# A change to a kernel

A Trainium2 kernel in Tile. Each change is traced through the code before it is run; then its result is given, and at the end why.

## The inputs

From the reference program:

~~~python
D_MODEL = 1024
BATCH = 1
SEQ = 1024
DEPTH = 2
DEC_BATCH = 1
DEC_SEQ = 32
PAST_LEN = 256
CHUNK = 64
N_MIXERS = 2
N_SGU_LAYERS = (DEPTH + 1) // 2
N_POOL_LAYERS = DEPTH // 2
D_SGU = 2 * D_MODEL
SGU_GROUPS = 8
SGU_GROUP_DIM = D_SGU // SGU_GROUPS
SGU_LEN = 128
POOL_WINDOWS = (2, 4, 8, 16)
POOL_GROUPS = len(POOL_WINDOWS)
POOL_GROUP_DIM = D_MODEL // POOL_GROUPS
POOL_MAX_W = max(POOL_WINDOWS)
POOL_STATE = POOL_MAX_W - 1
D_FF = 4 * D_MODEL
N_MOD = 6
EPS = 1e-6
kernel_name = "hybrid_sgu_pool_stream_encoder_step"
_drawn_inputs = setup_inputs
def setup_inputs(seed: int = 0) -> dict:
    key = jax.random.key(seed)
    ks = jax.random.split(key, 20)
    f32 = jnp.float32
    nrm = lambda k, shape, s=1.0: (jax.random.normal(k, shape, f32) * s)
    return {
        "x_prompt": nrm(ks[0], (BATCH, SEQ, D_MODEL)),
        "x_sample": nrm(ks[1], (DEC_BATCH, DEC_SEQ, D_MODEL)),
        "cache_pool": nrm(ks[2], (N_POOL_LAYERS, DEC_BATCH, POOL_STATE, D_MODEL)),
        "c_prompt": nrm(ks[3], (BATCH, D_MODEL)),
        "c_sample": nrm(ks[4], (DEC_BATCH, D_MODEL)),
        "g_norm": 1.0 + nrm(ks[5], (DEPTH, 4, D_MODEL), 0.05),
        "w_ada": nrm(ks[6], (DEPTH, D_MODEL, N_MOD * D_MODEL), 0.5 * D_MODEL ** -0.5),
        "b_ada": nrm(ks[7], (DEPTH, N_MOD * D_MODEL), 0.02),
        "sgu_w_in": nrm(ks[8], (N_SGU_LAYERS, D_MODEL, 2 * D_SGU), D_MODEL ** -0.5),
        "sgu_g_v": 1.0 + nrm(ks[9], (N_SGU_LAYERS, D_SGU), 0.05),
        "sgu_w_s": nrm(ks[10], (N_SGU_LAYERS, SGU_GROUPS, SGU_LEN, SGU_LEN), SGU_LEN ** -0.5),
        "sgu_b_s": 1.0 + nrm(ks[11], (N_SGU_LAYERS, SGU_GROUPS, SGU_LEN), 0.1),
        "sgu_w_out": nrm(ks[12], (N_SGU_LAYERS, D_SGU, D_MODEL), D_SGU ** -0.5),
        "pool_w_grp": nrm(ks[13], (N_POOL_LAYERS, POOL_GROUPS, POOL_GROUP_DIM, POOL_GROUP_DIM), POOL_GROUP_DIM ** -0.5),
        "pool_scale": 1.0 + nrm(ks[14], (N_POOL_LAYERS, D_MODEL), 0.1),
        "ffn_w_up": nrm(ks[15], (DEPTH, D_MODEL, D_FF), D_MODEL ** -0.5),
        "ffn_w_down": nrm(ks[16], (DEPTH, D_FF, D_MODEL), D_FF ** -0.5),
    }
def setup_inputs(seed=0):
    import zlib
    import numpy as np
    out = dict(_drawn_inputs(seed))
    spreads = {}
    factors = {}
    for name, (base, spread) in spreads.items():
        noise = np.random.default_rng([zlib.crc32(name.encode()), seed]).standard_normal(out[name].shape)
        drawn = base * np.exp(spread * noise) if base else spread * noise
        out[name] = __import__('jax').numpy.asarray(drawn.astype(out[name].dtype))
    for name, factor in factors.items():
        out[name] = (out[name] * factor).astype(out[name].dtype)
    return out
~~~

## The kernel

This version passes the check below. Parts that the changes do not touch are left out, as marked.

~~~python
from collections import deque
from contextlib import ExitStack
import concourse.bass as bass
import concourse.tile as tile
from concourse import mybir
from concourse.masks import make_identity
from concourse._compat import with_exitstack
F32 = mybir.dt.float32
F32R = mybir.dt.float32r
AF = mybir.ActivationFunctionType
ALU = mybir.AluOpType
AX = mybir.AxisListType
P = 128
D = 1024
KB = D // P
SEQ = 1024
DEC = 32
SGU = 2048
FF = 4096
EPS = 1e-6
HALO = 16
NV = 2
TILES = [(0, 384, 0), (384, 384, 0), (768, 256, DEC)]
NT = len(TILES)
W_SLOTS = 16
RAW_SLOTS = 3
WINDOWS = (2, 4, 8, 16)
# ... lines 28 to 53 left out
):
# ... lines 55 to 57 left out
    time = {"pe": 0.0, "dve": 0.0}
    def tick(us):
        time["pe"] += us
        time["dve"] = max(time["dve"], time["pe"] - 4.0)
    def on_dve(op, fixed, rate):
        def run(out, *args, **kw):
            n = 1
            for k in out.shape[1:]:
                n *= k
            time["dve"] += fixed + n / rate
            return op(out, *args, **kw)
        return run
# ... lines 70 to 72 left out
    def pool(name, **kw):
        return ctx.enter_context(tc.tile_pool(name=name, bufs=1, reuse_waits="tile", **kw))
    const = pool("const")
    work = pool("work")
# ... lines 77 to 95 left out
    vecs = [
        (const if i == 1 else small).tile([P, sum(k for _, k in parts)], F32, name=f"vec{i}")
        for i, parts in enumerate(rows)
    ]
    acc = [const.tile([P, KB, HALO + n], F32, name=f"acc{t}") for t, n in enumerate(ncol)]
    xd = [dram.tile([P, KB, n], F32, name=f"xd{t}") for t, n in enumerate(ncol)]
    vd = dram.tile([SEQ + DEC, SGU], F32, name="vd")
    LAST = [(0, 0, P), (P, 0, P), (ncol[-1] - P, P - DEC, DEC)]
    xsd = dram.tile([DEC, KB, P // DEC, ncol[-1]], F32, name="xsd")
    ident = const.tile([P, P], F32, name="ident")
    make_identity(nc, ident)
    onesr = const.tile([P, P], F32R, name="ones")
    one = work.tile([P, 384], F32, tag="c", bufs=3, name="one")
# ... lines 109 to 111 left out
    squares = small.tile([P, DEC], F32, name="squares")
# ... lines 113 to 119 left out
    inv = small.tile([P, 16], F32, name="inv")
    epsT = small.tile([P, 1], F32, name="eps")
# ... lines 122 to 124 left out
    def A(t, kb, c0=0, w=None):
        w = ncol[t] - c0 if w is None else w
        return acc[t][:, kb, HALO + c0 : HALO + c0 + w]
    def room(part, t, name, dtype=F32):
        return work.tile([P, KB, ncol[t]], dtype, tag=f"h{part}{t}", bufs=1, name=name)
    def ps_up(name):
        return psum.tile([P, 512], F32, tag="pu", bufs=2, name=name)
    def ps_dn(name):
        return psum.tile([P, 512], F32, tag="pd", bufs=3, name=name)
    def ps_ms(name):
        return psum.tile([P, 512], F32, tag="pm", bufs=3, name=name)
    def t_m(name):
        return work.tile([P, 384], F32, tag="m", bufs=3, name=name)
    def t_c(name):
        return work.tile([P, 384], F32, tag="c", bufs=3, name=name)
    def t_st(name):
        return small.tile([P, 4], F32, tag="st", bufs=6, name=name)
    def t_x(name, shape):
        return small.tile(shape, F32, tag="x3", bufs=3, name=name)
    def t_raw(name):
        return work.tile([P, 1024], F32, tag="raw", bufs=RAW_SLOTS, name=name)
    vec_rows = [t_m(f"row{i}") for i in range(3)]
    def load_vectors(queue, i, part):
        at = sum(k for _, k in rows[i][: part.start])
        for ap, k in rows[i][part]:
            queue.dma_start(vec_rows[i][at : at + k, :P], ap)
            at += k
    csil = small.tile([P, KB, NV], F32, name="csil")
    csil32 = work.tile([P, NV, 256], F32, tag="aa", bufs=2, name="csil32").rearrange(
        "p v (k m) -> p (v k) m", m=32
    )[:, 0:KB, :]
    def turn_conditions():
        raw = vec_rows[2]
        nc.vector.memset(csil32, 0.0)
        act(out=raw[0:16, P : 2 * P], in_=raw[0:16, :P], func=AF.Silu)
        act(out=raw[0:16, 2 * P : 2 * P + 1], in_=epsT[0:16, :], func=AF.Abs_reciprocal_sqrt)
        pt = ps_ms("csilT")
        nc.tensor.transpose(pt[:, 0:16], raw[0:16, P : 2 * P], ident[0:16, 0:16])
        nc.vector.tensor_copy(csil, pt[:, 0:16].rearrange("p (v k) -> p k v", v=NV))
        nc.vector.tensor_copy(csil32[:, :, 0:NV], csil)
    def turn_vectors():
        for raw, v in zip(vec_rows, vecs):
            n = v.shape[1]
            pt = ps_ms("rowT")
            nc.tensor.transpose(pt[:, :n], raw[:n, :P], ident[:n, :n])
            nc.vector.tensor_copy(v, pt[:, :n])
# ... lines 171 to 174 left out
    def g_of(l, f):
        return gT[:, (l * 4 + f) * 8 : (l * 4 + f) * 8 + 8]
    ssx = small.tile([P, 9], F32, name="ssx")
    nc.vector.memset(ssx, 1.0)
    shift = small.tile([P, 2, 2, KB, NV], F32, name="shift")
    coef = small.tile([P, 2, 4, NV, KB], F32, name="coef")
    stream = []
    witem = {}
    def add_w(key, ap, shape):
        stream.append(("w", key, ap, shape))
    def add_ada(l, j):
        sl, q = j // 2, j % 2
        ada_last[(l, sl)] = len(stream)
        stream.append(
            (
                "ada",
                (l, sl, q),
                w_ada[l][q * 512 : (q + 1) * 512, sl * 256 : (sl + 1) * 256].rearrange(
                    "(k p) f -> p k f", p=P
                ),
                (4, 256),
            )
        )
# ... lines 198 to 211 left out
    def add_x(b):
        if b < 8:
            ap = x_prompt[0, b * P : (b + 1) * P, :]
        else:
            ap = x_sample[0]
        stream.append(("x", b, ap, None))
    def v_item(p, q):
        return (
            ("v", p, q),
            sgu_w_in[0][q * 256 : (q + 1) * 256, SGU + p * 512 : SGU + (p + 1) * 512].rearrange(
                "(k p) f -> p k f", p=P
            ),
            (2, 512),
        )
    def w_vpiece(p):
        for q in range(4):
            add_w(*v_item(p, q))
    def w_groups(n):
        gs, _ = mixes[n]
        for g in gs:
            for k in range(2):
                f = 2 * g + k
                add_w(
                    ("u", n, g, k),
                    sgu_w_in[0][:, f * P : (f + 1) * P].rearrange("(k p) f -> p k f", p=P),
                    (8, P),
                )
        for q in range(2):
            for g in gs:
                add_w(
                    ("o", n, g, q),
                    sgu_w_out[0][g * 256 : (g + 1) * 256, q * 512 : (q + 1) * 512].rearrange(
                        "(k p) d -> p k d", p=P
                    ),
                    (2, 512),
                )
    def w_chunk(n):
        l, c, _ = passes[n]
        for j in range(4):
            f = 4 * c + j
            add_w(
                ("up", n, j),
                ffn_w_up[l][:, f * P : (f + 1) * P].rearrange("(k p) f -> p k f", p=P),
                (8, P),
            )
        for q in range(4):
            add_w(
                ("dn", n, q),
                ffn_w_down[l][c * 512 : (c + 1) * 512, q * 256 : (q + 1) * 256].rearrange(
                    "(j p) d -> p j d", p=P
                ),
                (4, 256),
            )
    every = list(range(NT))
    passes = [(0, c, [t]) for t in every for c in (0, 1)]
    passes += [(0, c, every) for c in range(2, 4)]
    passes += [(0, c, [t]) for t in every for c in range(4, 8)]
    passes += [(1, c, [t]) for t in every for c in range(4)]
    passes += [(1, c, every) for c in range(4, 6)]
    passes += [(1, c, every[:-1]) for c in (6, 7)]
    passes += [(1, c, [NT - 1]) for c in (6, 7)]
    rest = []
    def some_ada(n):
        for _ in range(min(n, len(rest))):
            add, l, j = rest.pop(0)
            add(l, j)
    for q in range(4):
        if q == 0:
            add_x(0)
        for j in (8 + 2 * q, 9 + 2 * q):
            add_ada(0, j)
        add_w(*v_item(0, q))
        for b in ((1, 2), (3, 4), (), (5,))[q]:
            add_x(b)
    for j in range(8):
        add_ada(0, j)
    first_ada = len(stream)
    for b in range(6, 9):
        add_x(b)
    w_vpiece(1)
    rest += [(add_ada, 0, j) for j in range(16, 40)] + [(add_wide, 0, j) for j in range(40, 48)]
    some_ada(8)
    for p in range(2, 4):
        w_vpiece(p)
        some_ada(8)
    rest += [(add_wide, 1, j) for j in (*range(8, 16), *range(8), *range(16, 48))]
    mixes = [((0, 1), every), ((2, 3), every), ((4, 5), every[:1]), ((6, 7), every[:1])]
    mixes += [((4, 5), every[1:]), ((6, 7), every[1:])]
    for n in range(len(mixes)):
        w_groups(n)
        if n < 2:
            some_ada(8)
    for n, (l, c, tiles) in enumerate(passes):
        w_chunk(n)
        if l == 0:
            some_ada(12 if len(tiles) > 1 else 4 if c in (4, 5) and tiles == every[:1] else 0)
        elif len(tiles) > 1:
            some_ada(4)
    some_ada(99)
    worder = [s[1] for s in stream if s[0] == "w"]
    wpos = {k: i for i, k in enumerate(worder)}
    wdone = set()
    raws = {}
    loads = {}
    state = {"issued": 0, "next": 0, "raw": 0, "used": 0, "folds": 0, "early": 0}
    deferred = []
    def in_raw(k):
        kind, key = stream[k][:2]
        return kind != "x" and not (kind == "ada" and k < first_ada)
    junk = room("l", NT - 1, "xsq")
    x_room = {}
    x_rows = {}
    def x_place(b):
        if b == 0:
            x_room["x"] = room("h", 1, "x_rows0")
        elif b in (3, 6):
            x_room["x"] = room("h", NT - 1, f"x_rows{b}")
        if b == 5:
            r = work.tile([P, 1024], F32, tag="W", bufs=W_SLOTS, name="x_rows5")
            return r.rearrange("p (k n) -> p k n", n=P)
        if b == 8:
            return junk[:, :, P : 2 * P]
        at = b % 3 * D
        flat = x_room["x"].rearrange("p k n -> p (k n)")
        return flat[:, at : at + D].rearrange("p (k n) -> p k n", n=P)
    def issue():
        while state["issued"] < len(stream):
            k = state["issued"]
            kind, key, ap, shape = stream[k]
            if k < first_ada and (kind == "ada" or key == 5):
                if state["early"] == W_SLOTS // 2:
                    return
                state["early"] += 1
            if in_raw(k):
                if state["raw"] == RAW_SLOTS:
                    return
                state["raw"] += 1
                r = t_raw(f"raw{k}")
            elif kind == "x":
                r = x_place(key)
            else:
                r = work.tile([P, 1024], F32, tag="W", bufs=W_SLOTS, name=f"raw{k}")
            if kind == "x":
                nr = P if key < 8 else DEC
                i = nc.sync.dma_start(
                    r[:nr], ap.rearrange("t (k n) -> t k n", n=P)
                )
            else:
                i = nc.sync.dma_start(r.rearrange("p (a b) -> p a b", a=shape[0]), ap)
            raws[k] = r
            loads[key] = i.ins
            state["issued"] += 1
    def do_w(key, r):
        wh = work.tile([P, 1024], F32R, tag="W", bufs=W_SLOTS, name="wh_" + "_".join(map(str, key)))
        wl = work.tile([P, 1024], F32R, tag="W", bufs=W_SLOTS, name="wl_" + "_".join(map(str, key)))
        act(out=wh, in_=r, func=AF.Copy)
        witem[key] = (wh, wl)
        if key[:2] == ("v", 0):
            def low():
                tt(out=wl, in0=r, in1=wh.bitcast(F32), op=ALU.subtract)
                state["raw"] -= 1
                issue()
            late_lo.append(low)
        else:
            tt(out=wl, in0=r, in1=wh.bitcast(F32), op=ALU.subtract)
    late_lo = []
    ada_acc = {}
    def ada_finish(l, which, k0, view):
# ... lines 380 to 396 left out
    def gather(name, parts):
        pa = ps_ms(name)
        for a, x in enumerate(parts):
            n = x.shape[1] * x.shape[2]
# ... lines 401 to 411 left out
    def do_ada_pe(l, sl, q, r):
        if q == 0:
            ada_acc[0] = ps_ms(f"ada{l}_{sl}")
        pa = ada_acc[0]
        for c in range(4):
# ... lines 417 to 428 left out
        nc.vector.transpose(out=s[:, :256], in_=pa[:, :256])
        def fold():
            x = s[:, :256].rearrange("p (h a j) -> p a h j", h=2, a=4)
            pb = gather(f"adat{l}_{sl}", [x[:, a, :, 0:NV] for a in range(4)])
            ada_finish(
                l, sl // 4, 2 * (sl % 4), pb[:, : 2 * NV].rearrange("p (k v) -> p k v", v=NV)
            )
        pe_folds.append(fold)
    def do_ada(l, sl, q, r, w):
        nq = w // 128
        if q == 0:
            aas = [
                work.tile([P, 512], F32, tag="aa", bufs=2, name=f"aa{l}_{sl}_{w}_{i}")
# ... lines 442 to 444 left out
            ada_acc["tiles"] = aas
# ... lines 446 to 454 left out
        if q < nq - 1:
            return
        ns = D // w
        i = sl % ns
        which = sl // ns
        if i == 0:
            ada_acc["sums"] = small.tile([P, NV, DEC], F32, tag="sums", bufs=2, name=f"sums{l}_{which}")
        sums = ada_acc["sums"]
        for j, x in enumerate(ada_acc["tiles"]):
            time["dve"] += 0.1 + 512 / 930.0
            nc.vector.transpose(out=r[:, j * 512 : (j + 1) * 512], in_=x)
        nb = w // DEC
        time["dve"] += 0.1 + 2 * w / 930.0
        nc.vector.tensor_reduce(
            out=sums[:, :, i * nb : (i + 1) * nb],
            in_=r[:, : 2 * w].rearrange("p (v b j) -> p v b j", v=NV, j=DEC),
            op=ALU.add,
            axis=AX.X,
        )
        if i < ns - 1:
            return
        state["folds"] += 1
        def fold():
            state["folds"] -= 1
            x = sums.rearrange("p v (k a) -> p a v k", a=4)
            pa = gather(f"ada{l}_{which}", [x[:, a] for a in range(4)])
            ada_finish(l, which, 0, pa[:, : NV * KB].rearrange("p (v k) -> p k v", v=NV))
        defer(fold, fold_lag[0])
    fold_lag = [3.0]
    def defer(step, us=None):
        at = 0.0 if us is None else max(time["pe"], time["dve"]) + us
        deferred.append((at, step))
    def run_deferred(force=False):
        n = len(deferred)
        while n > 0 and (force or deferred[0][0] <= time["pe"]):
            deferred.pop(0)[1]()
            n -= 1
    def x_squares(b):
        r = x_rows[b]
        nr = P if b < 8 else DEC
        act(
            out=junk[:nr, :, :P],
            in_=r[:nr],
            func=AF.Square,
            accum_out=ssx[:nr, b : b + 1],
        )
    def x_turn(b):
        r = x_rows[b]
        t = min(b // 3, 2)
        c0 = (b - 3 * t) * P
        nr = P if b < 8 else DEC
        for half in range(2):
            pt = ps_ms(f"xT{b}_{half}")
            for i in range(4):
                k = half * 4 + i
                nc.tensor.transpose(
                    pt[:, i * nr : (i + 1) * nr], r[:nr, k, :], ident[:nr, :nr]
                )
            dst = acc[t][:, half * 4 : half * 4 + 4, HALO + c0 : HALO + c0 + nr]
            src = pt[:, : 4 * nr].rearrange("p (a b) -> p a b", a=4)
            if half == 0 or t == 0:
                nc.vector.tensor_copy(dst, src)
            else:
                act(out=dst, in_=src, func=AF.Copy)
    def do_x(b, r):
        x_rows[b] = r
    def stream_ready():
        k = state["next"]
        if k >= len(stream):
            return False
        if stream[k][0] == "w":
            i = wpos[stream[k][1]] - W_SLOTS // 2
            return i < 0 or worder[i] in wdone
        return True
    def stream_step():
        k = state["next"]
        kind, key, ap, shape = stream[k]
        issue()
        run_deferred(force=folds_hold(kind, key))
        r = raws.pop(k)
        if kind == "w":
            do_w(key, r)
        elif kind == "wide":
            do_ada(*key, r, 512)
        elif kind == "ada":
            if k < first_ada:
                do_ada_pe(*key, r)
            else:
                do_ada(*key, r, 256)
        else:
            do_x(key, r)
        state["next"] += 1
        if k < first_ada and (kind == "ada" or key == 5):
            state["early"] -= 1
        if in_raw(k) and not (kind == "w" and key[:2] == ("v", 0)):
            state["raw"] -= 1
        issue()
    def folds_hold(kind, key):
        if kind not in ("ada", "wide"):
            return False
        ns = 4 if kind == "ada" else 2
        return key[2] == 0 and key[1] % ns == 0 and state["folds"] > 1
    def stream_waits():
        kind, key = stream[state["next"]][:2]
        if kind == "w":
            return bool(fillers) and wpos[key] > state["used"] + 5 and time["dve"] > time["pe"] + 1.0
        if folds_hold(kind, key):
            return True
        return kind in ("ada", "wide") and time["dve"] > time["pe"] + 0.5
    def need_w(key):
        state["used"] = max(state["used"], wpos[key])
        while key not in witem:
            assert stream_ready(), key
            stream_step()
        return witem[key]
    def need_ada(l, which):
        k = max(ada_last[(l, which * 4 + i)] for i in range(4))
        while state["next"] <= k:
            assert stream_ready()
            stream_step()
        run_deferred(True)
        run_deferred(True)
    def w_finish(key):
        wdone.add(key)
# ... lines 579 to 581 left out
    def pull(force=False):
        def open_(f):
            return force or gates.get(f[0], 0.0) <= time["pe"]
        if sticky:
            f = sticky[-1]
            if not open_(f):
                return False
            sticky.pop()
        else:
            f = next((f for f in list(fillers)[:2] if open_(f)), None)
            if f is None:
                return False
        try:
            step = next(f[1])
        except StopIteration:
            fillers.remove(f)
# ... lines 598 to 603 left out
    def weave(streams=1):
        if streams:
            n = 0
            run_deferred()
            while n < streams and stream_ready() and not stream_waits():
                stream_step()
                n += 1
        while time["dve"] < time["pe"] and fillers:
            if not pull():
                break
    def finish(tag):
        while any(f[0] == tag for f in fillers):
            pull(True)
    def diagonals(t, r0, blk, dg, tag):
        pb = ps_ms(f"pb_{tag}")
        for b, (c0, w) in enumerate(blk):
            act(out=dg[:w, c0 : c0 + w], in_=ident[:w, :w], func=AF.Copy, scale=r0[:w, b : b + 1])
        for b, (c0, w) in enumerate(blk):
            mm(pb[:, c0 : c0 + w], ones[:w, :], dg[:w, c0 : c0 + w], start=True, stop=True)
        return pb
    def roots(r0, ms, q, ss):
        ts(ms, ss, 1.0 / D, EPS, op0=ALU.mult, op1=ALU.add)
        act(out=r0, in_=ms, func=AF.Abs_reciprocal_sqrt)
        tt(out=q, in0=r0, in1=r0, op=ALU.mult)
        stt(out=q, in0=q, scalar=-0.5, in1=ms, op0=ALU.mult, op1=ALU.mult)
        stt(out=r0, in0=q, scalar=1.5, in1=r0, op0=ALU.add, op1=ALU.mult)
    def spread(t, ss, tag, out, dg):
        npr, nsm = TILES[t][1], TILES[t][2]
        blk = [(c * P, P) for c in range(npr // P)] + ([(npr, nsm)] if nsm else [])
        nb = len(blk)
        ms, r0, q = t_st(f"ms_{tag}"), t_st(f"r0_{tag}"), t_st(f"q_{tag}")
        roots(r0[:, :nb], ms[:, :nb], q[:, :nb], ss[:, :nb])
        yield False
        out.append(diagonals(t, r0, blk, dg, tag))
        yield False
    class Stat:
        def __init__(self, t, tag, split=True):
            self.t, self.tag, self.n, self.split = t, tag, ncol[t], split
        def square(self, k, src=None):
# ... lines 643 to 670 left out
            if k + w == KB and self.split:
                self.parts = [
                    work.tile([P, 384], F32R, tag=g, bufs=3, name=f"s{g}_{self.tag}") for g in "cm"
# ... lines 674 to 684 left out
        def finish(self, out):
            n = self.n
            yield 1.2
            pn = ps_ms(f"pn_{self.tag}")
            for i, x in enumerate(self.parts):
                mm(pn[:, :n], onesr, x[:, :n], start=i == 0, stop=i == 1)
            tick(0.4)
            q = t_m(f"q_{self.tag}")[:, :n]
            r = work.tile([P, 384], F32, tag="rr", bufs=2, name=f"r_{self.tag}")[:, :n]
# ... lines 694 to 700 left out
    def residual(st, l, cf, tag, out, store=True, stat=True):
# ... lines 702 to 704 left out
        def load(k2):
            xos[k2] = t_x(f"xo_{tag}_{k2}", [P, 2, n])
            nc.sync.dma_start(xos[k2], xd[t][:, 2 * k2 : 2 * k2 + 2, :])
        got = []
        yield from st.finish(got)
        r = got[0]
        st2 = Stat(t, tag + "x")
        for half in range(2):
            for k2 in (2 * half, 2 * half + 1):
                load(k2)
            for k2 in (2 * half, 2 * half + 1):
                for k in (2 * k2, 2 * k2 + 1):
                    for c0, w, v in segs[t]:
# ... lines 718 to 732 left out
        if store:
            nc.sync.dma_start(xd[t], acc[t][:, :, HALO:])
        out.append(st2)
    def modulate(st, l, cf, sh, keep=False):
        t = st.t
        got = []
        yield from st.finish(got)
        yield from apply(t, l, cf, sh, got[0])
# ... lines 741 to 774 left out
    def first_norm(t):
        n = ncol[t]
        nb = 3
        cp = t_c(f"r_h0_{t}")
        got = []
        yield from spread(t, ssx[:, 3 * t : 3 * t + nb], f"h0_{t}", got, cp)
        act(out=cp[:, :n], in_=got[0][:, :n], func=AF.Copy)
        yield "statistics"
        yield from apply(t, 0, 0, 0, cp, keep=True)
    def scaled(t, ks, c0, w):
        if hh[t] is None:
            hh[t] = room("h", t, f"hx_{t}", F32R)
            hl[t] = room("l", t, f"lx_{t}", F32R)
        for k in ks:
            act(
                out=hh[t][:, k, c0 : c0 + w],
                in_=A(t, k, c0, w),
                func=AF.Copy,
                scale=coef[:, 0, 0, 0, k : k + 1],
            )
        for k in ks:
            stt(
                out=hl[t][:, k, c0 : c0 + w],
                in0=A(t, k, c0, w),
                scalar=coef[:, 0, 0, 0, k : k + 1],
                in1=hh[t][:, k, c0 : c0 + w].bitcast(F32),
                op0=ALU.mult,
                op1=ALU.subtract,
            )
    def full(t):
        cp = t_c(f"r_h0_{t}")
        pb = diagonals(t, rv[:, 3 * t : 3 * t + 3], [(c * P, P) for c in range(3)], cp, f"h0_{t}")
        act(out=cp[:, : ncol[t]], in_=pb[:, : ncol[t]], func=AF.Copy)
        yield False
        yield from apply(t, 0, 0, 0, cp, keep=True)
    def products(ps, n, terms):
        last = len(terms) - 1
        tick(3 * len(terms) * (0.004 + n / 2265.0))
        for i, (wh, wl, rh, rl) in enumerate(terms):
            mm(ps[:, :n], wh, rh, start=i == 0, stop=False)
            mm(ps[:, :n], wh, rl, start=False, stop=False)
            mm(ps[:, :n], wl, rh, start=False, stop=i == last)
    rv = small.tile([P, 9], F32, name="rv")
    rms = small.tile([P, 9, 2], F32, name="rms")
    parts_of_shift = small.tile([P, KB, 2], F32R, name="parts_of_shift")
    bias = []
    ssqv = small.tile([P, 9, 4], F32, name="ssqv")
# ... lines 822 to 844 left out
    def v_end(ps, p, b):
# ... lines 846 to 848 left out
        if p == 0 and b < 6:
            stt(out=vt, in0=ps, scalar=rv[:, b : b + 1], in1=bias[0], op0=ALU.mult, op1=ALU.add)
            z = vt
        elif b == 8:
# ... lines 853 to 856 left out
        act(out=ps[:m, :], in_=vt[:m, :], func=AF.Square, accum_out=ssqv[:m, b, p : p + 1])
        nc.sync.dma_start(vd[b * P : b * P + m, p * 512 : (p + 1) * 512], vt[:m, :])
    def statistics(h):
        while next(h) != "statistics":
            pass
    def stream_to(kind, key):
        k = max(i for i, s in enumerate(stream) if s[0] == kind and s[1] == key)
        while state["next"] <= k:
            stream_step()
        run_deferred()
    early_ps = [(ps_dn if b < 3 else ps_up)(f"pv0_{b}") for b in range(5)]
    h2 = first_norm(NT - 1)
    def early_mm(bs, ks, second):
        for b in bs:
            t, c0 = b // 3, b % 3 * P
            for k in ks:
                wh, wl = witem[("v", 0, k // 2)]
                tick(0.23 if second else 0.46)
                a_h, a_l = hh[t][:, k, c0 : c0 + P], hl[t][:, k, c0 : c0 + P]
                w = slice(k % 2 * 512, k % 2 * 512 + 512)
                for a in (a_h,) if second else (a_h, a_l):
                    mm(
                        early_ps[b],
                        a,
                        (wl if second else wh)[:, w],
                        start=k == 0 and a is a_h and not second,
                        stop=k == KB - 1 and second,
                    )
    def early_end(bs):
        for b in bs:
            v_end(early_ps[b], 0, b)
    def slice_(sl):
        stream_to("ada", (0, sl, 1))
    def fold():
        pe_folds.pop(0)()
    def weights(p, q):
        stream_to("w", ("v", p, q))
    def shift_products():
        x = shift[:, 0, 0, :, 0]
        act(out=parts_of_shift[:, :, 0], in_=x, func=AF.Copy)
        tt(
            out=parts_of_shift[:, :, 1],
            in0=x,
            in1=parts_of_shift[:, :, 0].bitcast(F32),
            op=ALU.subtract,
        )
        prow = ps_ms("prow")
        for k in range(KB):
            for w in witem[("v", 0, k // 2)]:
                mm(
                    prow[0:2, :],
                    parts_of_shift[:, k, :],
                    w[:, k % 2 * 512 : k % 2 * 512 + 512],
                    start=k == 0 and w is witem[("v", 0, 0)][0],
                    stop=k == KB - 1 and w is witem[("v", 0, 3)][1],
                )
        row = work.tile([P, 512], F32, tag="aa", bufs=2, name="shift_row")
        act(out=row[0:2, :], in_=prow[0:2, :], func=AF.Copy)
        return row
    def spread_shift(row):
        pbias = ps_ms("pbias")
        mm(pbias, ones[0:2, :], row[0:2, :], start=True, stop=True)
        bias.append(work.tile([P, 512], F32, tag="aa", bufs=2, name="shift_rows"))
        act(out=bias[0], in_=pbias, func=AF.Copy)
    front, rear = (0, 1, 2), (3, 4)
    with tc.manual_schedule():
        load_vectors(nc.sync, 2, slice(0, 2))
        issue()
        load_vectors(nc.gpsimd, 0, slice(0, 1))
        load_vectors(nc.gpsimd, 1, slice(0, 1))
        load_vectors(nc.gpsimd, 2, slice(2, 4))
        act(out=vec_rows[2][64:80, P : P + 1], in_=epsT[64:80, :], func=AF.Silu)
        turn_conditions()
        stream_to("x", 0)
        x_turn(0)
        turn_vectors()
        slice_(4)
        x_squares(0)
        fold()
        weights(0, 0)
        scaled(0, (0, 1), 0, P)
        late_lo.pop()()
        early_mm((0,), (0, 1), False)
        stream_to("x", 2)
        x_turn(1)
        early_mm((0,), (0, 1), True)
        x_turn(2)
        scaled(0, (0, 1), P, 2 * P)
        early_mm((1, 2), (0, 1), False)
        early_mm((1, 2), (0, 1), True)
        x_squares(1)
        slice_(5)
        fold()
        weights(0, 1)
        scaled(0, (2, 3), 0, 3 * P)
        late_lo.pop()()
        x_squares(2)
        early_mm(front, (2, 3), False)
        stream_to("x", 4)
        x_turn(3)
        early_mm(front, (2, 3), True)
        x_turn(4)
        scaled(1, (0, 1), 0, 2 * P)
        early_mm(rear, (0, 1), False)
        early_mm(rear, (0, 1), True)
        x_squares(3)
        scaled(1, (2, 3), 0, 2 * P)
        slice_(6)
        fold()
        early_mm(rear, (2, 3), False)
        early_mm(rear, (2, 3), True)
        weights(0, 2)
        scaled(0, (4, 5), 0, 3 * P)
        late_lo.pop()()
        x_squares(4)
        early_mm(front, (4, 5), False)
        scaled(1, (4, 5), 0, 2 * P)
        early_mm(front, (4, 5), True)
        slice_(7)
        fold()
        early_mm(rear, (4, 5), False)
        early_mm(rear, (4, 5), True)
        weights(0, 3)
        scaled(0, (6, 7), 0, 3 * P)
        late_lo.pop()()
        early_mm(front, (6, 7), False)
        scaled(1, (6, 7), 0, 2 * P)
        early_mm(front, (6, 7), True)
        stream_to("x", 5)
        x_squares(5)
        x_turn(5)
        roots(rv[:, 0:6], rms[:, 0:6, 0], rms[:, 0:6, 1], ssx[:, 0:6])
        slice_(0)
        fold()
        early_mm(rear, (6, 7), False)
        early_mm(rear, (6, 7), True)
        scaled(1, range(KB), 2 * P, P)
        slice_(1)
        fold()
        early_ps.append(ps_ms("pv0_5"))
        early_mm((5,), range(0, 4), False)
        early_mm((5,), range(0, 4), True)
        slice_(2)
        fold()
        early_mm((5,), range(4, 6), False)
        early_mm((5,), range(4, 6), True)
        f0 = full(0)
        next(f0)
        slice_(3)
        fold()
        row = shift_products()
        next(f0)
        early_mm((5,), range(6, 8), False)
        early_mm((5,), range(6, 8), True)
        spread_shift(row)
        stream_to("x", 8)
        weights(1, 0)
        next(f0)
        early_end((0, 1))
        weights(1, 1)
        next(f0)
        for b in (6, 7, 8):
            x_squares(b)
            x_turn(b)
        weights(1, 2)
        next(f0)
        weights(1, 3)
        early_end((2, 3, 4, 5))
        f1 = full(1)
        next(f1)
        ps = ps_dn("pv1_0")
        v_mm(ps, 1, 0, range(KB))
        next(h2)
        next(f1)
        next(f1)
        v_end(ps, 1, 0)
        ps = ps_dn("pv1_1")
        v_mm(ps, 1, 1, range(KB))
        next(f1)
        next(f1)
        v_end(ps, 1, 1)
        statistics(h2)
        ps = ps_dn("pv1_2")
        v_mm(ps, 1, 2, range(KB))
        v_end(ps, 1, 2)
        for _ in h2:
            pass
    hs = []
    for half in range(2):
        x = work.tile([P, 384], F32R, tag="rr", bufs=2, name=f"hs{half}")[:, : 8 * DEC].rearrange(
            "p (k n) -> p k n", k=4
        )
        ks = slice(4 * half, 4 * half + 4)
        nc.vector.tensor_copy(x[:, :, 0:DEC], hh[NT - 1][:, ks, 256 : 256 + DEC])
        nc.vector.tensor_copy(x[:, :, DEC:], hl[NT - 1][:, ks, 256 : 256 + DEC])
        hs.append(x)
    def v_rms(t):
        c = slice(3 * t, 3 * t + 3)
        x, m, q = rv[:, c], rms[:, c, 0], rms[:, c, 1]
        nc.vector.tensor_reduce(out=x, in_=ssqv[:, c, :], op=ALU.add, axis=AX.X)
        ts(m, x, 1.0 / SGU, EPS, op0=ALU.mult, op1=ALU.add)
        act(out=x, in_=m, func=AF.Sqrt)
        nc.vector.reciprocal(out=x, in_=x)
        tt(out=q, in0=x, in1=x, op=ALU.mult)
        stt(out=q, in0=q, scalar=-0.5, in1=m, op0=ALU.mult, op1=ALU.mult)
        stt(out=x, in0=q, scalar=1.5, in1=x, op0=ALU.add, op1=ALU.mult)
    v_order = [(1, b) for b in range(3, 6)] + [(p, b) for p in range(2) for b in range(6, 9)]
    v_order += [(p, b) for p in range(2, 4) for b in range(9)]
    time["dve"] = time["pe"] + 8.0
    for p, b in v_order:
        ps = ps_dn(f"pv{p}_{b}")
        v_mm(ps, p, b, range(KB))
        v_end(ps, p, b)
        if p == 2 and b < NT:
            with tc.issue_after(loads[("v", 2, 3)]):
                nc.sync.dma_start(xd[b], acc[b][:, :, HALO:])
        if p == 3 and b % 3 == 2:
            v_rms(b // 3)
        weave()
    def sgu_state():
        for q in range(4):
            vs = t_x(f"vst{q}", [P, 512])
            nc.sync.dma_start(vs[:DEC, :], vd[SEQ : SEQ + DEC, q * 512 : (q + 1) * 512])
            gb = t_x(f"gvb{q}", [P, 512])
            nc.sync.dma_start(
                gb[:DEC, :], sgu_g_v[0, q * 512 : (q + 1) * 512].partition_broadcast(DEC)
            )
            stt(
                out=vs[:DEC, :],
                in0=vs[:DEC, :],
                scalar=rv[:DEC, 8:9],
                in1=gb[:DEC, :],
                op0=ALU.mult,
                op1=ALU.mult,
            )
            nc.sync.dma_start(state_sgu_sample[0, 0, :, q * 512 : (q + 1) * 512], vs[:DEC, :])
            yield False
    fillers.append(("state", sgu_state()))
    fold_lag[0] = 0.3
    pending = []
    def flush():
        while pending:
            pending.pop(0)()
    def t_hid(kind, name):
        return work.tile([P, 384], F32R, tag="h" + kind, bufs=5, name=name)
    def split(dst_hi, dst_lo, src, n):
        act(out=dst_hi[:, :n], in_=src[:, :n], func=AF.Copy)
        tt(out=dst_lo[:, :n], in0=src[:, :n], in1=dst_hi[:, :n].bitcast(F32), op=ALU.subtract)
    def accumulate(t, d, ps, first):
        n = ncol[t]
        if first:
            act(out=A(t, d), in_=ps[:, :n], func=AF.Copy)
        else:
            tt(out=A(t, d), in0=A(t, d), in1=ps[:, :n], op=ALU.add)
    def up_terms(wkey, t):
        wh, wl = need_w(wkey)
        return [
            (wh[:, k * P : (k + 1) * P], wl[:, k * P : (k + 1) * P], hh[t][:, k, :], hl[t][:, k, :])
            for k in range(KB)
        ]
    sgu_stack = ExitStack()
    sgu = sgu_stack.enter_context(tc.tile_pool(name="sgu", bufs=1, reuse_waits="tile"))
    def sgu_group(g):
        wt = sgu.tile([P, P], F32, tag="wt", bufs=2, name=f"wt{g}")
        nc.sync.dma_start(wt, sgu_w_s[0, g])
        bb = sgu.tile([P, P], F32, tag="bs", bufs=2, name=f"bs{g}")
        nc.scalar.dma_start(bb, sgu_b_s[0, g].partition_broadcast(P))
        def turn():
            pt = ps_ms(f"wsT{g}")
            nc.tensor.transpose(pt[:, :P], wt, ident)
            nc.vector.tensor_copy(wt, pt[:, :P])
            nc.vector.memset(wt[64:P, 0:64], 0.0)
        return wt, bb, [turn]
    def sgu_item(p, t, mix, after):
        gs, tiles = mixes[p]
# ... lines 1132 to 1137 left out
        def inputs(g):
            vl = vls[g] = t_x(f"vl{g}_{t}", [P, 3, 256])
            nc.sync.dma_start(
                vl[:, :nch, :],
                vd[col0 : col0 + npr, g * 256 : (g + 1) * 256].rearrange("(c p) d -> p c d", p=P),
            )
            if nsm:
                nc.gpsimd.memset(vl[:, nch, :], 0.0)
                nc.sync.dma_start(
                    vl[:nsm, nch, :], vd[SEQ : SEQ + nsm, g * 256 : (g + 1) * 256]
                )
        def factors(g):
            wt, _, turn = mix[g]
            while turn:
                turn.pop()()
            wr = wrs[g] = t_m(f"wr{g}_{t}")
            for c in range(nch):
                b = col0 // P + c
                ts(wr[:, c * P : (c + 1) * P], wt, rv[:, b : b + 1], None, op0=ALU.mult)
            if nsm:
                nc.vector.memset(wr[:, npr : npr + nsm], 0.0)
                ts(wr[:nsm, npr : npr + nsm], wt[:nsm, :nsm], rv[:nsm, 8:9], None, op0=ALU.mult)
        us = []
        def up(g, k):
            if k == 0:
                inputs(g)
            ps = ps_up(f"pu{g}_{t}_{k}")
            products(ps, n, up_terms(("u", p, g, k), t))
            if k == 0:
                factors(g)
            if last:
                w_finish(("u", p, g, k))
            u = t_m(f"u{g}_{t}_{k}")
            act(out=u[:, :n], in_=ps[:, :n], func=AF.Gelu_apprx_tanh)
            us.append(u)
        def gate(g):
# ... lines 1174 to 1195 left out
            for k, sp in enumerate(sps):
# ... lines 1197 to 1206 left out
                if nsm:
# ... lines 1208 to 1214 left out
                    )
                tt(out=s[:, :n], in0=s[:, :n], in1=us.pop(0)[:, :n], op=ALU.mult)
                a, b = t_hid("h", f"ush{g}_{t}_{k}"), t_hid("l", f"usl{g}_{t}_{k}")
                split(a, b, s, n)
# ... lines 1219 to 1247 left out
    def ffn_item(p, t, after):
        l, c, tiles = passes[p]
# ... lines 1250 to 1252 left out
        def up(j):
            ps = ps_up(f"pf{l}_{c}_{t}_{j}")
            products(ps, n, up_terms(("up", p, j), t))
            if last:
                w_finish(("up", p, j))
            r = t_m(f"r{l}_{c}_{t}_{j}")
            act(out=r[:, :n], in_=ps[:, :n], func=AF.Relu)
            a, b = t_hid("h", f"fh{l}_{c}_{t}_{j}"), t_hid("l", f"fl{l}_{c}_{t}_{j}")
            act(out=r[:, :n], in_=r[:, :n], func=AF.Square)
            split(a, b, r, n)
            hid.append((a, b))
        def down():
            for d in range(KB):
# ... lines 1266 to 1274 left out
                if d == 0 and after is not None:
                    st = Stat(t, f"rf{l}_{t}", l == 0 or t < NT - 1)
                if after is not None:
                    st.square(d)
# ... lines 1279 to 1295 left out
    def scale_last(d):
        t = NT - 1
        if d == 0:
# ... lines 1299 to 1305 left out
            for i, (c0, r0, nr) in enumerate(LAST):
                for r1 in range(r0, r0 + nr, DEC):
                    nc.sync.dma_start(
                        last_ps["raw"][r1 : r1 + DEC, i, :].rearrange("p (m n) -> p m n", n=DEC),
                        src[:, :, c0 + r1 : c0 + r1 + DEC],
# ... lines 1311 to 1319 left out
    def turn_last(d):
        half = d // 4
        for i, (c0, _, _) in enumerate(LAST):
            if d % 4 == 0:
                take = ps_up if half == 0 and i < 2 else (ps_ms if half == 0 or i < 2 else ps_dn)
                last_ps[(i, half)] = take(f"yT{i}_{half}")
            nc.tensor.transpose(
                last_ps[(i, half)][:, (d % 4) * P : (d % 4 + 1) * P], A(NT - 1, d, c0, P), ident
            )
    def mix_to_ffn(st, l):
        t = st.t
        out = []
        need_ada(l, 2)
        yield from residual(st, l, 1, f"r1_{l}_{t}", out)
        if l == 1 and t == NT - 1:
            for q in range(P // DEC):
                nc.sync.dma_start(xsd[:, :, q, :], acc[t][DEC * q : DEC * (q + 1), :, HALO:])
        need_ada(l, 4)
        yield from modulate(out[0], l, 2, 3)
    def to_ffn0(st):
        fillers.append((f"ffn0_{st.t}", mix_to_ffn(st, 0)))
    for p, (gs, tiles) in enumerate(mixes):
# ... lines 1342 to 1347 left out
    def to_pool(st):
# ... lines 1349 to 1351 left out
        def run():
# ... lines 1353 to 1359 left out
            if nsm:
                ext = t_m("ext")
                pool_ext["e"] = ext.rearrange("p (k c) -> p k c", k=KB)
                for half in range(2):
                    cr = t_x(f"cache{half}", [P, 512])
                    nc.sync.dma_start(cr[:15, :], cache_pool[0, 0, :, half * 512 : (half + 1) * 512])
                    pt = ps_ms(f"cacheT{half}")
                    for i in range(4):
                        k = half * 4 + i
                        nc.tensor.transpose(
                            pt[:, i * 16 : i * 16 + 15], cr[:15, i * P : (i + 1) * P], ident[:15, :15]
                        )
                    nc.vector.tensor_copy(
                        pool_ext["e"][:, half * 4 : half * 4 + 4, 1:16],
                        pt[:, :64].rearrange("p (a b) -> p a b", a=4)[:, :, 0:15],
                    )
# ... lines 1376 to 1402 left out
            if t == NT - 1:
# ... lines 1404 to 1406 left out
                ):
                    for half in range(2):
                        so = t_x(f"stp_{nm}{half}", [P, 512])
                        pt = ps_ms(f"stT_{nm}{half}")
                        tick(0.5)
                        for i in range(4):
                            nc.tensor.transpose(
                                pt[:16, i * P : (i + 1) * P], src[:, half * 4 + i, :], ident
                            )
                        nc.vector.tensor_copy(so[:16, :], pt[:16, :])
                        nc.sync.dma_start(out_ap[:, half * 512 : (half + 1) * 512], so[1:16, :])
                    yield False
            parts = [(acc[t][:, :, 0 : HALO + npr], npr, 0, "p")]
# ... lines 1420 to 1467 left out
            for g in range(4):
# ... lines 1469 to 1472 left out
                else:
                    wg = late.tile([P, 2, 256], F32, tag="wg", bufs=1, name=f"wg{t}_{g}")
                nc.sync.dma_start(wg, pool_w_grp[0, g].rearrange("(k p) d -> p k d", p=P))
                pss = []
                for e in range(2):
# ... lines 1478 to 1487 left out
    def run_ffn(l, after):
        for p, (pl, c, tiles) in enumerate(passes):
            if pl != l:
                continue
            for t in tiles:
                if c == 0:
                    if any(f[0] == f"ffn{l}_{t}" for f in fillers):
                        flush()
                    finish(f"ffn{l}_{t}")
                ffn_item(p, t, after if c == 7 else None)
    run_ffn(0, to_pool)
    def to_out(st):
# ... lines 1500 to 1506 left out
        def last():
# ... lines 1508 to 1530 left out
            for i, (_, r0, nr) in enumerate(LAST):
                rows = slice(r0, r0 + nr)
                for half in range(2):
                    d = slice(half * 512, half * 512 + 512)
                    stt(
                        out=xt[rows, i, d],
                        in0=last_ps[(i, half)][rows, :],
                        scalar=r[rows, i : i + 1],
                        in1=xt[rows, i, d],
                        op0=ALU.mult,
                        op1=ALU.add,
                    )
                    nc.sync.dma_start(dsts[i][:, d], xt[rows, i, d])
            yield False
        def run():
# ... lines 1546 to 1554 left out
            for k in range(KB):
                time["dve"] += 0.1 + npr / 930.0
                nc.vector.transpose(out=turned[:, k, :], in_=A(t, k))
                for q in range(P // DEC):
                    (nc.gpsimd if q == 3 else nc.sync).dma_start(
                        dst[q, k],
                        turned[DEC * q : DEC * (q + 1), k, :].rearrange("p (b c) -> p b c", c=DEC),
# ... lines 1562 to 1568 left out
_INS = [
# ... lines 1570 to 1573 left out
_OUTS = [
# ... lines 1575 to 1580 left out
def kernel(**inputs):
# ... lines 1582 to 1590 left out
    for name in _INS:
        a = _np.ascontiguousarray(inputs[name])
        arrays[f"in_{name}_dram"] = a
        args.append(
            nc.dram_tensor(
# ... lines 1596 to 1598 left out
    for i, (shape, dtype) in enumerate(_OUTS):
        dt = _mybir.dt.from_np(_np.dtype(dtype))
        args.append(nc.dram_tensor(f"out_{i}_dram", shape, dt, kind="ExternalOutput").ap())
# ... lines 1602 to 1606 left out
~~~

## The check

Each version is built for the chip and then run in the instruction-level simulator with its race detector on. The run must end, and the outputs must be finite and agree with the reference within bounds. A version can fail by a data race, a semaphore race, a deadlock, NaN or inf, wrong values, a read of memory that it has not written, or a refusal by the build. The simulator fills memory that was never written with NaN and refuses most reads of bytes that still belong to an earlier tile. Tile gives a tile its slot at its first write; tiles of one tag take their slots in the order in which the code first writes them, while other ready work may be reordered; a deadlock over slots is found when the kernel is built.

## Change 1, to the kernel above

~~~diff
--- before.py
+++ after.py
@@ -281,7 +281,7 @@
         for j in (8 + 2 * q, 9 + 2 * q):
             add_ada(0, j)
         add_w(*v_item(0, q))
-        for b in ((1, 2), (3, 4), (), (5,))[q]:
+        for b in ((1, 2), (), (3, 4, 5), ())[q]:
             add_x(b)
     for j in range(8):
         add_ada(0, j)
@@ -512,7 +512,7 @@
                 )
             dst = acc[t][:, half * 4 : half * 4 + 4, HALO + c0 : HALO + c0 + nr]
             src = pt[:, : 4 * nr].rearrange("p (a b) -> p a b", a=4)
-            if half == 0 or t == 0:
+            if half == 0 or b == 0:
                 nc.vector.tensor_copy(dst, src)
             else:
                 act(out=dst, in_=src, func=AF.Copy)
@@ -918,9 +918,12 @@
         mm(pbias, ones[0:2, :], row[0:2, :], start=True, stop=True)
         bias.append(work.tile([P, 512], F32, tag="aa", bufs=2, name="shift_rows"))
         act(out=bias[0], in_=pbias, func=AF.Copy)
-    front, rear = (0, 1, 2), (3, 4)
+    def roots_of(t):
+        c = slice(3 * t, 3 * t + 3)
+        roots(rv[:, c], rms[:, c, 0], rms[:, c, 1], ssx[:, c])
+    front, rear = (0, 1, 2), (3, 4, 5)
     with tc.manual_schedule():
-        load_vectors(nc.sync, 2, slice(0, 2))
+        load_vectors(nc.scalar, 2, slice(0, 2))
         issue()
         load_vectors(nc.gpsimd, 0, slice(0, 1))
         load_vectors(nc.gpsimd, 1, slice(0, 1))
@@ -935,93 +938,87 @@
         fold()
         weights(0, 0)
         scaled(0, (0, 1), 0, P)
-        late_lo.pop()()
         early_mm((0,), (0, 1), False)
         stream_to("x", 2)
         x_turn(1)
+        x_turn(2)
+        late_lo.pop()()
         early_mm((0,), (0, 1), True)
-        x_turn(2)
         scaled(0, (0, 1), P, 2 * P)
+        slice_(5)
         early_mm((1, 2), (0, 1), False)
+        fold()
         early_mm((1, 2), (0, 1), True)
-        x_squares(1)
-        slice_(5)
-        fold()
         weights(0, 1)
         scaled(0, (2, 3), 0, 3 * P)
+        slice_(6)
+        early_mm(front, (2, 3), False)
         late_lo.pop()()
-        x_squares(2)
-        early_mm(front, (2, 3), False)
-        stream_to("x", 4)
-        x_turn(3)
+        fold()
         early_mm(front, (2, 3), True)
-        x_turn(4)
-        scaled(1, (0, 1), 0, 2 * P)
-        early_mm(rear, (0, 1), False)
-        early_mm(rear, (0, 1), True)
-        x_squares(3)
-        scaled(1, (2, 3), 0, 2 * P)
-        slice_(6)
-        fold()
-        early_mm(rear, (2, 3), False)
-        early_mm(rear, (2, 3), True)
         weights(0, 2)
         scaled(0, (4, 5), 0, 3 * P)
+        x_squares(1)
+        x_squares(2)
+        early_mm(front, (4, 5), False)
         late_lo.pop()()
-        x_squares(4)
-        early_mm(front, (4, 5), False)
-        scaled(1, (4, 5), 0, 2 * P)
+        stream_to("x", 5)
+        slice_(7)
+        x_turn(3)
         early_mm(front, (4, 5), True)
-        slice_(7)
         fold()
-        early_mm(rear, (4, 5), False)
-        early_mm(rear, (4, 5), True)
+        x_turn(4)
         weights(0, 3)
         scaled(0, (6, 7), 0, 3 * P)
+        x_turn(5)
+        early_mm(front, (6, 7), False)
         late_lo.pop()()
-        early_mm(front, (6, 7), False)
-        scaled(1, (6, 7), 0, 2 * P)
+        scaled(1, (0, 1), 0, 3 * P)
         early_mm(front, (6, 7), True)
-        stream_to("x", 5)
-        x_squares(5)
-        x_turn(5)
-        roots(rv[:, 0:6], rms[:, 0:6, 0], rms[:, 0:6, 1], ssx[:, 0:6])
+        roots_of(0)
         slice_(0)
+        early_ps.append(ps_ms("pv0_5"))
+        early_mm(rear, (0, 1), False)
         fold()
-        early_mm(rear, (6, 7), False)
-        early_mm(rear, (6, 7), True)
-        scaled(1, range(KB), 2 * P, P)
-        slice_(1)
-        fold()
-        early_ps.append(ps_ms("pv0_5"))
-        early_mm((5,), range(0, 4), False)
-        early_mm((5,), range(0, 4), True)
-        slice_(2)
-        fold()
-        early_mm((5,), range(4, 6), False)
-        early_mm((5,), range(4, 6), True)
         f0 = full(0)
         next(f0)
+        early_mm(rear, (0, 1), True)
+        scaled(1, (2, 3), 0, 3 * P)
+        slice_(1)
+        early_mm(rear, (2, 3), False)
+        fold()
+        early_mm(rear, (2, 3), True)
+        scaled(1, (4, 5), 0, 3 * P)
+        next(f0)
+        slice_(2)
+        early_mm(rear, (4, 5), False)
+        fold()
         slice_(3)
+        scaled(1, (6, 7), 0, 3 * P)
+        early_mm(rear, (4, 5), True)
         fold()
+        next(f0)
+        early_mm(rear, (6, 7), False)
         row = shift_products()
+        for b in (3, 4, 5):
+            x_squares(b)
+        early_mm(rear, (6, 7), True)
+        spread_shift(row)
         next(f0)
-        early_mm((5,), range(6, 8), False)
-        early_mm((5,), range(6, 8), True)
-        spread_shift(row)
+        roots_of(1)
+        early_end((0,))
         stream_to("x", 8)
         weights(1, 0)
-        next(f0)
-        early_end((0, 1))
+        early_end((1,))
         weights(1, 1)
         next(f0)
+        early_end((2,))
+        weights(1, 2)
         for b in (6, 7, 8):
             x_squares(b)
             x_turn(b)
-        weights(1, 2)
-        next(f0)
         weights(1, 3)
-        early_end((2, 3, 4, 5))
+        early_end((3, 4, 5))
         f1 = full(1)
         next(f1)
         ps = ps_dn("pv1_0")
~~~

### Trace

1. The diff, hunk by hunk.
 - Stream: x blocks 3, 4 and 5 move to after `v_item(0, 2)`. This touches the order of DMAs, tag "W" (x5), the rooms of `x_place`, and the `early` and `raw` counters.
 - `x_turn`: for b = 1, 2 the second half is evacuated by ScalarE instead of VectorE, PSUM tag "pm" to `acc[0]`.
 - `roots_of(t)` covers three columns of `rv`, `rms`, `ssx`. `rear` gains block 5.
 - `load_vectors(nc.scalar, 2, ...)` moves a load from the SP queue to the ACT queue.
 - The schedule is reordered: turns, squares, slices, folds, late low parts, `early_mm`, `full(0)`, `roots_of`, `early_end`.

2. The small hunks.
 - `nc.scalar.dma_start` writes `vec_rows[2]` rows. The reads in `turn_conditions` are ordered on the tile by Tile, and the Trainium skill lists ACT as an HWDGE issuer. Closed.
 - ScalarE may read fp32 PSUM and write SBUF, and `act(out=dst, in_=src, func=AF.Copy)` has equal shapes [128, 4, 128]. Closed.
 - `roots_of(0)` reads `ssx[:, 0:3]`. `x_squares(0)`, `(1)` and `(2)` are all traced earlier. `roots_of(1)` reads columns 3 to 5, written by the loop `for b in (3, 4, 5)` before it. Each precedes its `early_end`.

3. The sixth bank of `early_ps`: `early_ps.append(ps_ms("pv0_5"))` now precedes `early_mm(rear, (0, 1), False)`, so index 5 exists when it is first used. It holds one "pm" slot of three until `early_end((3, 4, 5))`. Two remain for folds, `diagonals`, `prow`, `pbias` and `xT`. `slice_(2)` and `slice_(3)` follow each other with `fold()` between, and `slice_` allocates one `ada` bank that the vector transpose reads. No printed line keeps two other "pm" tiles open across a third first write, as `diagonals` is copied within `full`. Some of `apply` and the `ada_finish` lines are left out, so this is not carried further.

4. The new stream order, with the early items (W slots, `kind == "ada" or key == 5`) numbered:
 x0; ada8 (1), ada9 (2); v00; x1, x2; ada10 (3), ada11 (4); v01; ada12 (5), ada13 (6); v02; x3, x4, x5 (7); ada14 (8), ada15 (9); v03; ada0 to ada7 (10 to 17); x6, x7, x8; v10 and on.
 `issue()` stops at `state["early"] == W_SLOTS // 2`, which is 8, so early item n is issued once n − 8 have been consumed. Before the change x5 was item 9, after ada15.

5. Can the rooms cope? Item 17 (ada7) is issued at the end of the ada15 step, since 9 are then consumed. In that same `issue()`, x6 follows, with `x_room["x"] = room("h", NT - 1, "x_rows6")`. Tag "hh2" has one buffer, still held by `x_rows3`, whose readers `x_turn(3)`, `x_turn(4)`, `x_squares(3)` and `x_squares(4)` all come later. The x6 DMA therefore waits on the SP queue. Does anything before `x_squares(4)` need a DMA behind x6? ada0 to ada7 and v03 are ahead of it, and v10 is first used at `weights(1, 0)`. By itself this waits without a cycle on the printed lines.

6. Tag "W" is counted next, 16 slots. When is an early credit given back, and when is the slot? `stream_step` does `state["early"] -= 1` after `do_x`, and `do_x` only does `x_rows[b] = r`. So x5's credit returns at `stream_to("x", 5)`, but its tile ("x_rows5", tag "W") is read by `x_turn(5)` and `x_squares(5)` later. For ada items the step itself reads `r`, so there credit and slot agree.

7. The count at the point after `stream_to("x", 5)`. `weights(0, 0)`, `(0, 1)` and `(0, 2)` have run and their `late_lo.pop()()` too: wh and wl of v00, v01, v02 hold 6 slots. Consumed early items are 7 (ada8 to ada13, x5), so 15 are issued. Live: x5, ada14, ada15, ada0 to ada5, which is 9. Sum 15.
 `slice_(7)` consumes ada14 and ada15, and their two `issue()` calls start ada6 and ada7. Live: 6 + x5 + ada0 to ada7 (8) = 15.
 The issue is not held up by `raw`: three late low parts have run, so v03 is already issued ahead of ada0.

8. Next `weights(0, 3)` calls `do_w`: `act(out=wh, ...)` takes slot 16. Then `x_turn(5)`, `early_mm(front, (6, 7), False)` and `late_lo.pop()()`, whose `tt(out=wl, ...)` is the first write of a 17th W tile. Which of the 16 occupants can be freed?
 - wh/wl of v00 to v02: read again by `early_mm(rear, ...)` and `shift_products()`, all later.
 - wh of v03: read later as well.
 - ada0 to ada7: read in `slice_(0)` and after, all later.
 - x5: `x_turn(5)` is before, but `x_squares(5)` is far below, after `shift_products()`.
 So every release depends on an instruction traced after this `tt`.

9. Could those later readers run ahead while VectorE stands at the `tt`? PE: the next instruction group is `early_mm(front, (6, 7), True)`, which reads `wl` of v03, written by that very `tt`. PE starts and completes matmuls in program order, as the Trainium skill's tensor engine page states. In this manual schedule PE also keeps the written order, so PE stands before the `slice_(0)` work and the `rear` matmuls. ScalarE: it can do the `scaled(1, (0, 1), ...)` copies, then meets `act(out=r0, ...)` of `roots_of(0)`, which needs `ts(ms, ...)` from VectorE, behind the blocked `tt`. In this manual schedule it keeps the written order, so `x_squares(5)` is never reached. Part of `do_ada_pe` is left out, but its reads of `r` are traced at `slice_(0)`, past the blocked points of PE and VectorE; ScalarE also stands at `roots_of(0)` before it.

10. Is forward waiting alone already present before the change, which would make step 8 harmless? There, at `weights(0, 3)`, 8 early items were consumed (ada8 to ada15), in flight x5 and ada0 to ada6: 8 + 8 = 16, which fits. The 17th tile was ada7, a DMA issued at `stream_to("x", 5)`, with `x_squares(5)` and `x_turn(5)` right behind it and not depending on ada7. That wait resolves. Here the 17th tile is `wl` of v03, and the releasers sit behind its consumers, so the wait closes a cycle: `tt` → slot → `x_squares(5)` or ada0 → PE/ScalarE → `tt`.

11. Weighing. The numerical changes, the PSUM append and the new ACT copies close, and the x6 wait is survivable alone. The W overflow is certain from the printed counters: 17 tiles for 16 slots inside a manually ordered schedule, with all releases behind the blocked write. It should show as a slot deadlock when the kernel is built, before any value is computed.

Verdict before the run: it deadlocks (chance of passing: 4 in 100).

### Result

The version deadlocked.

~~~text
DeadlockException: Deadlock detected!
Tile bs2_3061 (needed by I-3062, InstDMACopy from kernel.py::1120) is waiting for a slot of tag 'bs' of pool 'sgu' (bufs=2); all of that tag's slots are held by bs0_2150, bs1_2154.
Tile wt2_3059 (needed by I-3060, InstDMACopy from kernel.py::1118) is waiting for a slot of tag 'wt' of pool 'sgu' (bufs=2); all of that tag's slots are held by wt0_2148, wt1_2152.
Tile x_rows6_388 (needed by I-389, InstDMACopy from kernel.py::356) is waiting for a slot of tag 'hh2' of pool 'work' (bufs=1); all of that tag's slots are held by x_rows3_158.
Tile wl_v_0_3_434 (needed by I-464, InstTensorTensor from kernel.py::68) is waiting for a slot of tag 'W' of pool 'work' (bufs=16); all of that tag's slots are held by raw18_259, raw19_272, raw20_280, raw21_313, raw22_321, raw23_371, raw24_378, raw25_386, wh_v_0_0_219, wh_v_0_1_301, wh_v_0_2_349, wh_v_0_3_433, wl_v_0_0_220, wl_v_0_1_302, wl_v_0_2_350, x_rows5_161.
If the tiles on a line above must be live at the same time, raise bufs= for their tag or give some of them another tag.
  line 1599, in kernel: with _tile.TileContext(nc) as tc:
~~~

## Trying a fix

Steps 7 to 9 found this fault: `wl_v_0_3_434` is the seventeenth "W" tile, and the sixteen listed holders include `x_rows5_161`. This repair releases that slot first; `x_squares(5)`, its last reader, needs nothing behind the blocked `tt`.

~~~diff
--- before.py
+++ after.py
@@ -972,4 +972,5 @@
         scaled(0, (6, 7), 0, 3 * P)
         x_turn(5)
+        x_squares(5)
         early_mm(front, (6, 7), False)
         late_lo.pop()()
@@ -1001,5 +1002,5 @@
         early_mm(rear, (6, 7), False)
         row = shift_products()
-        for b in (3, 4, 5):
+        for b in (3, 4):
             x_squares(b)
         early_mm(rear, (6, 7), True)
~~~

With `x_turn(5)` and `x_squares(5)` both ahead of the late low part, the x5 slot frees and `wl` of v03 takes it: eight weight tiles and ada0 to ada7 fill exactly 16. Column 5 of `ssx` is still ready before `roots_of(1)`. `x_rows6` still waits for `x_squares(4)`, which nothing printed blocks. The remaining risk is a hidden wait in left-out lines of `apply` or the folds; it weighs little. Chance of passing: 88 in 100.

The patched version passed the check.

The run confirms that freeing x5's slot before the late low part ends the deadlock, and that the x6 wait, left as it was, resolves; the patched version was not run on a chip. It cures the fault for the check and keeps the new stream order. It gives up only the late place of `x_squares(5)`, now ahead of the `scaled(1, ...)` copies on ScalarE. At that subtract the "W" tag has no spare slot.

## Why change 1 failed

A tile's first write waits for a slot of its tag, and a slot is freed by the tile's last access, for x5 its last reader, not by the counter: `do_x` only does `x_rows[b] = r`, yet the step then returns x5's credit. Before the change x5's credit was not yet returned at `weights(0, 3)`, so `issue()` stopped at ada6 and the late `wl` took the sixteenth slot.

On a chip. The build stops while the instructions are being ordered, so no program exists and nothing reaches a chip.

The trace in hindsight. The verdict was right and by the real cause. Steps 7 and 8 decided it: 6 + 1 + 8 = 15, then `wh` makes 16 and `wl` the seventeenth. Step 10's count for the earlier kernel also recounts.

Step 5's wait of x6 on x_rows3 shows in the message; the patched version still issues x6 before those readers, and there the wait resolves. Step 3 left the PSUM banks open, because lines of `apply` and `ada_finish` are left out, though step 11 then counted the append as closed; the patched version keeps that bank order and passes. Step 9 noted the hidden part of `do_ada_pe`, and what it said of PE and ScalarE does not rest on it.

To carry over. When a stream is reordered in a manual schedule, count the tag's live tiles at each first write and compare the point where a credit counter is returned with the tile's last access. Where the count passes the tag's slots, the build deadlocks only if no holder's last access can run before the write that waits for the slot.
